# A change to a kernel

A Trainium2 kernel in Tile. Each change is traced through the code before it is run; then its result is given, and at the end why.

## The inputs

From the reference program:

~~~python
D_MODEL = 1024
BATCH = 1
SEQ = 512
DEPTH = 2
DEC_BATCH = 8
DEC_SEQ = 4
PAST_LEN = 2048
PAGE_SIZE = 128
HEAD_DIM = 64
SWA_Q_HEADS = 8
SWA_KV_HEADS = 2
SWA_GROUP = SWA_Q_HEADS // SWA_KV_HEADS
WINDOW = 128
ROPE_THETA = 10000.0
GLA_HEADS = 4
GLA_DK = 64
GLA_DV = 128
GLA_LOWRANK = 16
GLA_GATE_TEMP = 16.0
GLA_CHUNK = 64
MEM_LEN = 256
XA_HEADS = 4
XA_HEAD_DIM = 128
XA_W = XA_HEADS * XA_HEAD_DIM
D_FF = 2816
EPS = 1e-6
SWA_Q_W = SWA_Q_HEADS * HEAD_DIM
SWA_KV_W = SWA_KV_HEADS * HEAD_DIM
GLA_K_W = GLA_HEADS * GLA_DK
GLA_V_W = GLA_HEADS * GLA_DV
MIX_W = SWA_Q_W + GLA_V_W
_IN_WIDTHS = (SWA_Q_W, SWA_KV_W, SWA_KV_W, GLA_K_W, GLA_K_W, GLA_V_W, GLA_V_W, GLA_LOWRANK)
IN_W = sum(_IN_WIDTHS)
IN_SPLITS = tuple(int(s) for s in np.cumsum(_IN_WIDTHS)[:-1])
kernel_name = "hymba_swa_gla_macaron_memxattn_step"
~~~

The reference program's inputs, by name, type and shape:

~~~text
x_prompt: float32 [1, 512, 1024]
x_sample: float32 [8, 4, 1024]
cache_swa_k: float32 [2, 8, 128, 2, 64]
cache_swa_v: float32 [2, 8, 128, 2, 64]
state_gla: float32 [2, 8, 4, 64, 128]
cache_mem_k: float32 [2, 8, 256, 4, 128]
cache_mem_v: float32 [2, 8, 256, 4, 128]
mem_prompt: float32 [1, 256, 1024]
ffn1_norm: float32 [2, 1024]
ffn1_wg: float32 [2, 1024, 2816]
ffn1_wu: float32 [2, 1024, 2816]
ffn1_wd: float32 [2, 2816, 1024]
mix_norm: float32 [2, 1024]
w_in: float32 [2, 1024, 2320]
swa_q_norm: float32 [2, 64]
swa_k_norm: float32 [2, 64]
swa_sinks: float32 [2, 8]
gla_w_gate: float32 [2, 16, 256]
gla_b_gate: float32 [2, 256]
gla_out_norm: float32 [2, 128]
w_out: float32 [2, 1024, 1024]
xa_norm: float32 [2, 1024]
mem_norm: float32 [2, 1024]
xa_wq: float32 [2, 1024, 512]
xa_wk: float32 [2, 1024, 512]
xa_wv: float32 [2, 1024, 512]
xa_q_norm: float32 [2, 128]
xa_k_norm: float32 [2, 128]
xa_wo: float32 [2, 512, 1024]
ffn2_norm: float32 [2, 1024]
ffn2_wg: float32 [2, 1024, 2816]
ffn2_wu: float32 [2, 1024, 2816]
ffn2_wd: float32 [2, 2816, 1024]
~~~

## The kernel

This version passes the check below. Parts that the changes do not touch are left out, as marked.

~~~python
from contextlib import ExitStack, contextmanager, nullcontext
import concourse.bass as bass
import concourse.tile as tile
from concourse import mybir
from concourse._compat import with_exitstack
F32 = mybir.dt.float32
F32R = mybir.dt.float32r
U32 = mybir.dt.uint32
AF = mybir.ActivationFunctionType
ALU = mybir.AluOpType
AX = mybir.AxisListType
PSUM = bass.MemoryType.PSUM
L = 2
D = 1024
KB = 8
T = 512
NB = 8
NT = 4
S = NB * NT
N = T + S
HN = N // 2
FF = 22
CHUNKS = [2, 4, 4, 4, 4, 4]
MEM = 256
SL_GU1, SL_DN1, SL_IN, SL_OUT = 0, 44, 66, 84
SL_XK, SL_XV, SL_XQ, SL_XO = 92, 96, 100, 104
SL_GU2, SL_DN2, NSL = 108, 152, 174
C_G1, C_GM, C_GX, C_G2, C_GMEM = 0, 8, 16, 24, 32
C_QN, C_KN, C_ON, C_XQN, C_XKN, C_BG, C_SK, C_SKS, NC = 40, 41, 42, 43, 44, 45, 47, 55, 56
K_COS, K_SIN, K_RST, K_ID = 0, 544, 1088, 1632
K_MC, K_MP, K_NEG, K_SMP, K_BAT = 1760, 1888, 2016, 2144, 2464
K_SUM, K_ROW, K_HQ, K_HX, M_PRV, M_GLA, M_GLS, K_END = 2472, 2536, 2792, 2800, 2804, 2932, 3060, 3092
TOK = (0, 128, 256, 384, N - 128)
BUFS = {"big": 9, "raw": 3, "hi": 3, "lo": 2, "u": 3, "r": 1}
ATT = {"cache": 2, "z": 6, "s": 5, "pt": 5}
FFN = {"z": 2, "e": 4, "sum": 2, "hs": 3, "ls": 3, "hd": 2, "ld": 2, "t": 3}
PLAIN = (3, 3)
MIX = (
    "rot 0, gate, key 0, query 1, value 2, query 0, key 1, qdecay 1, value 3, kdecay 1, value 3, kdecay 1, kdecay "
    "0, sv, value 2, value 0, rot 0, kdecay 0, qdecay 0, value 1, value 0, value 1, gla 0, gla 1, glas, gla 0, "
    "gla 1, gla 2, rot 1, gla 0, gla 2, glas, rot 2, gla 1, gated 0, gla 3, rot 2, rot 1, rot 3, gla 2, rot 4, "
# ... lines 42 to 48 left out
CROSS = (
# ... lines 50 to 54 left out
def run(order, steps):
    live = {}
    for step in order.split(", "):
        if step not in live:
            name, *args = step.split()
            live[step] = steps[name](*map(int, args))
        if live[step] is not None:
            next(live[step], None)
    assert all(next(g, 0) == 0 for g in live.values() if g is not None)
# ... lines 64 to 89 left out
):
    nc = tc.nc
    act, dve, pe, pool = nc.scalar, nc.vector, nc.tensor, nc.gpsimd
    cst = ctx.enter_context(tc.tile_pool(name="cst", bufs=1))
    bigp = ctx.enter_context(tc.tile_pool(name="big", bufs=BUFS["big"]))
    wp = ctx.enter_context(tc.tile_pool(name="w", bufs=1))
    tp = ctx.enter_context(tc.tile_pool(name="tmp", bufs=1))
    smp = ctx.enter_context(tc.tile_pool(name="sm", bufs=4))
    pm = ctx.enter_context(tc.tile_pool(name="pm", bufs=2, space=PSUM))
    pa = ctx.enter_context(tc.tile_pool(name="pa", bufs=4, space=PSUM))
    def big(dt=F32):
        return bigp.tile([128, 4, N], dt, tag="big", name="big")
    lay, lasting, kc = None, {}, None
    km = cos = sin = rst = sum_q = sum_x = sum_k = neg = qbd = gbd = am = ams = None
    def tmp(tag, dt=F32):
        if tag in BUFS:
            return tp.tile([128, N], dt, tag=tag, bufs=BUFS[tag], name=tag)
        return lay.tile([128, N], dt, tag=tag, bufs=lasting[tag], name=tag)
    def cache():
        return lay.tile([128, 1024], F32, tag="cache", bufs=lasting["cache"], name="cache")
    @contextmanager
    def phase(name, bufs):
        nonlocal lay, lasting
        with tc.tile_pool(name=name, bufs=1, reuse_waits="tile") as lay:
            lasting = bufs
            yield
        lay = None
    def attention_tiles():
        nonlocal kc, km, cos, sin, rst, sum_q, sum_x, sum_k, neg, qbd, gbd, am, ams
        kc = lay.tile([128, K_END], F32, name="kc")
# ... lines 120 to 125 left out
        qbd = lay.tile([128, NB, 32], F32, name="qbd")
        gbd = lay.tile([128, 2, N], F32, name="gbd")
        am = [lay.tile([128, 4, 128], F32, name=f"am{i}") for i in range(2)]
        ams = lay.tile([32, 4, 32], F32, name="ams")
        for t in (*am, ams, gbd, qbd):
            pool.memset(t, 0.0)
    def psm():
        return pm.tile([128, 2, 512], F32, tag="pm", name="pm")
    def psa():
        return pa.tile([128, 512], F32, tag="pa", name="pa")
    def psp():
        return [psa(), psa()]
    def half_of(ps, h, n):
        return ps[h][:, :n] if isinstance(ps, list) else ps[:, h, :n]
    def hv(t):
        return t.rearrange("p (a n) -> p a n", a=2)
    fetched = []
    def load(l, i):
        raw = wp.tile([128, 1024], F32, tag="raw", bufs=BUFS["raw"], name="raw")
        fetched[:] = [nc.sync.dma_start(out=raw, in_=wts[l, i]).ins]
        return raw
    xt = [cst.tile([128, N], F32, name=f"x{m}") for m in range(KB)]
    col = cst.tile([128, L, NC], F32, name="col")
# ... lines 149 to 154 left out
    ident = cst.tile([128, 128], F32, name="ident")
    nc.sync.dma_start(out=ident, in_=consts[:, K_ID:K_ID + 128])
    eps = cst.tile([128, 1], F32, name="eps")
    dve.memset(eps, 1e-6)
    spare = cst.tile([128, 1], F32, name="spare")
    act.activation(out=spare, in_=eps, func=AF.Square)
    nsink = cst.tile([128, L, 9], F32, name="nsink")
    dve.tensor_scalar(out=nsink, in0=col[:, :, C_SK:C_SK + 9], scalar1=-1.0, scalar2=None, op0=ALU.mult)
    ones = cst.tile([128, 128], F32, name="ones")
    pool.memset(ones, 1.0)
    warm = psa()
    for _ in range(14):
        pe.matmul(warm[:, 0:128], ones, ones, start=True, stop=True)
    one = ones[:, 0:1]
    def weights(l, i):
        raw = ready.pop(0) if ready else load(l, i)
        hi = wp.tile([128, 1024], F32R, tag="hi", bufs=BUFS["hi"], name="hi")
        lo = wp.tile([128, 1024], F32R, tag="lo", bufs=BUFS["lo"], name="lo")
        act.copy(out=hi, in_=raw)
        dve.tensor_tensor(out=lo, in0=raw, in1=hi.bitcast(F32), op=ALU.subtract)
        return hi, lo
    def split(src, hi, lo):
        act.copy(out=hi, in_=src)
        dve.tensor_tensor(out=lo, in0=src, in1=hi.bitcast(F32), op=ALU.subtract)
    def product(ps, terms, first=False, cuts=None):
        if first:
            steps = [q for wh, wl, xh, xl in terms for q in ((wh, xh), (wh, xl), (wl, xh))]
        else:
            steps = [q for wh, _, xh, xl in terms for q in ((wh, xh), (wh, xl))]
            steps += [(wl, xh) for _, wl, xh, _ in terms]
        for i, (w, x) in enumerate(steps):
            for h, s in enumerate(cuts or halves()):
                if s is not None:
                    pe.matmul(half_of(ps, h, s.stop - s.start), w, x[:, s], start=i == 0, stop=i == len(steps) - 1)
    def rows(n=5):
        return smp.tile([128, 2, n, 1], F32, tag="rows", bufs=3, name="rows")
    def by_token(ps, c, sq, cols):
        for b, t in enumerate(TOK):
            pe.matmul(ps[:, b, c:c + cols.shape[1]], sq[:, t:t + 128], cols, start=True, stop=True)
    def roots(rt, ps, inv):
        act.activation(out=rt[:, 0], in_=ps, func=AF.Sqrt, scale=inv, bias=eps)
        dve.reciprocal(out=rt[:, 0], in_=rt[:, 0])
        dve.tensor_tensor(out=rt[:, 1], in0=rt[:, 0], in1=rt[:, 0], op=ALU.mult)
    def inverse(parts, rt, inv, w, scale):
        n = rt.shape[2]
        v = smp.tile([128, 5, 8], F32, tag="inv", bufs=4, name="inv")[:, 0:n, 0:w]
        for b, ps in parts:
# ... lines 202 to 228 left out
    def by_row(v, w, mask):
        ps = psa()[:, 0:2 * w].rearrange("p (g h) -> p g h", g=2)
        for g in range(2):
            pe.matmul(
                ps[:, g, :], kc[:, K_ROW + 128 * g:K_ROW + 128 * g + 128], v[:, 4, 0:w], start=True, stop=True
            )
        f = smp.tile([128, 2, 9], F32, tag="byrow", bufs=2, name="byrow")
        dve.tensor_tensor(
            out=f[:, :, 0:w], in0=ps, in1=kc[:, mask:mask + w].unsqueeze(1).to_broadcast([128, 2, w]), op=ALU.mult
        )
        dve.tensor_reduce(out=f[:, :, 8:9], in_=f[:, :, 0:w], axis=AX.X, op=ALU.add)
        return f[:, :, 8]
    def spread_tokens(ps, tail, v):
        for b in range(4):
            pe.transpose(ps[:, b * 128:b * 128 + 128], v[:, b].to_broadcast([128, 128]), ident)
        pe.matmul(tail, v[:, 4].to_broadcast([128, 128]), ident[:, 96:128], start=True, stop=True)
    class Normed:
        def __init__(self, g):
            self.g = g
            self.hi, self.lo = [big(F32R), big(F32R)], [big(F32R), big(F32R)]
            self.th, self.tl = [], []
            self.acc = tmp("u")
            self.r = tmp("r")
            self.rt = rows()
        def operands(self, m):
            g = self.g[:, m:m + 1]
            hi, lo = self.hi[m // 4][:, m % 4, :], self.lo[m // 4][:, m % 4, :]
            act.activation(out=hi, in_=xt[m], func=AF.Copy, scale=g)
            dve.scalar_tensor_tensor(
                out=lo, in0=xt[m], scalar=g, in1=hi.bitcast(F32), op0=ALU.mult, op1=ALU.subtract
            )
# ... lines 260 to 275 left out
        def block(self, m):
            if m < KB - 2:
                self.operands(m)
                self.squares(m)
            else:
                self.squares(m)
                self.operands(m)
        def terms(self, hi, lo):
            out = []
            for k in range(KB):
                c = slice(k * 128, k * 128 + 128)
                out.append((hi[:, c], lo[:, c], self.hi[k // 4][:, k % 4, :], self.lo[k // 4][:, k % 4, :]))
            return out
        def sums(self, i):
            if i % 2 == 0:
                self.th.append(lay.tile([128, 2, 4, HN], F32R, tag="t", bufs=lasting["t"], name="t"))
                self.tl.append(
                    lay.tile([128, 2, 4, HN], F32R, tag="t", bufs=lasting["t"], name="t") if i == 0
                    else big(F32R).rearrange("p (i a) (b n) -> p i (a b) n", i=2, b=2)
                )
            w = lay.tile([128, 2, 4, HN], F32, tag="y", name="y")
# ... lines 297 to 308 left out
        def half(self, i, e, h):
            k = 2 * i + e
            s = slice(h * HN, h * HN + HN)
            return self.hi[k // 4][:, k % 4, s], self.lo[k // 4][:, k % 4, s]
        def sum(self, i, j):
            return self.th[i // 2][:, i % 2, j], self.tl[i // 2][:, i % 2, j]
        def scaled(self, ps, dst):
            if isinstance(ps, list):
                for h, s in enumerate(halves()):
                    dve.tensor_tensor(out=dst[:, s], in0=ps[h][:, :HN], in1=self.r[:, s], op=ALU.mult)
            else:
                dve.tensor_tensor(out=hv(dst), in0=ps[:, :, :HN], in1=hv(self.r), op=ALU.mult)
    def residual(ps, m, scale, nxt, cuts=None):
        if cuts is None:
            parts = [(hv(xt[m]), ps[:, :, :HN])]
        else:
            parts = [(xt[m][:, s], ps[:, h, :s.stop - s.start]) for h, s in enumerate(cuts)]
        for x, p in parts:
            if scale == 1.0:
                dve.tensor_tensor(out=x, in0=p, in1=x, op=ALU.add)
            else:
                dve.scalar_tensor_tensor(out=x, in0=p, scalar=scale, in1=x, op0=ALU.mult, op1=ALU.add)
        if nxt is not None:
            nxt.block(m)
    def halves():
        return [slice(0, HN), slice(HN, N)]
    def taken(ps, g, dst):
        sq = tmp("u")
        act.activation(out=hv(dst), in_=ps[:, :, :HN], func=AF.Copy, scale=g)
        act.activation(out=hv(sq), in_=ps[:, :, :HN], func=AF.Square)
        return sq
    def ffn(l, nx, gu, dn, nxt, late=False, aside=None):
        def up(f, hh, hl):
            g, u = psp() if f == 1 else psm(), psm()
            hi, lo = weights(l, gu + 2 * f)
# ... lines 344 to 356 left out
        def up_fast(f, hh, hl, fill):
# ... lines 358 to 361 left out
            hab, lab = (wp.tile([128, 4, 2, 128], F32R, tag=t, bufs=BUFS[t], name=t) for t in ("hi", "lo"))
            split(rg.rearrange("p (i e c) -> p i e c", e=2, c=128), hab, lab)
            def summed(p, q):
                t = lay.tile([128, 2, 4, 128], F32, tag="sum", bufs=lasting["sum"], name="sum")
                for e, (x, y) in enumerate((p, q)):
                    dve.tensor_tensor(out=t[:, e], in0=t[:, 0] if x is None else x, in1=y, op=ALU.add)
                h, o = (lay.tile([128, 2, 4, 128], F32R, tag=g, bufs=lasting[g], name=g) for g in ("hs", "ls"))
                split(t, h, o)
                return t, h, o
            t13, h13, l13 = summed((c, d), (a, c))
            t24, h24, l24 = summed((t13[:, 0], a), (None, b))
            hd, ld = (lay.tile([128, 4, 128], F32R, tag=g, bufs=lasting[g], name=g) for g in ("hd", "ld"))
            split(d, hd, ld)
            def part(ps, first, w, x):
                hi, lo, at = w
                steps = [(at(hi, i), y) for i in range(4) for y in x(i)] + [(at(lo, i), x(i)[0]) for i in range(4)]
                for i, (u, v) in enumerate(steps):
                    pe.matmul(ps, u, v, start=first and i == 0, stop=i == len(steps) - 1, skip_group_check=not first)
# ... lines 380 to 386 left out
            def extra():
                return lay.tile([128, HN], F32, tag="e", bufs=lasting["e"], name="e")
# ... lines 389 to 448 left out
        for _ in down(*prev, nxt):
            pass
    def swa_scores(l, n, w, qt, kt, fq):
# ... lines 452 to 459 left out
        ps = psm().rearrange("p e (j k) -> p j e k", j=2)
# ... lines 461 to 477 left out
        sm = smp.tile([128, 4, 4], F32, tag="sm", name="sm")
# ... lines 479 to 506 left out
    def swa_values(n, pts, vtok, ah, al):
        o = psa()
        for w in range(2):
            for i, p in enumerate(pts[w]):
                for kv in range(2):
                    rows = slice(64 * kv, 64 * kv + 64)
                    pe.matmul(
                        o[rows, 256 * w:256 * w + 256], vtok[:, n - i, rows],
                        p.rearrange("p (j e q) -> p e j q", j=2, e=2)[:, kv], start=i == 0, stop=i == len(pts[w]) - 1,
                    )
        q = slice(n * 128, n * 128 + 128)
        split(o.rearrange("p (j k) -> p j k", j=4), ah[:, :, q], al[:, :, q])
    def swa_sample(l, qt, kt, fq, vs, ah, al):
# ... lines 520 to 530 left out
        ps = psa()[:, :320].rearrange("p (g k) -> p g k", g=2)
# ... lines 532 to 543 left out
        dve.tensor_tensor(
            out=s, in0=ps, in1=kc[:, K_SMP:K_SMP + 320].rearrange("p (g k) -> p g k", g=2), op=ALU.add
        )
        yield 1
        sm = smp.tile([128, 4, 4], F32, tag="sm", name="sm")
# ... lines 549 to 557 left out
        act.activation(out=es, in_=nm, func=AF.Exp, bias=col[:, l, C_SKS:C_SKS + 1])
        dve.tensor_tensor(out=su, in0=su, in1=es, op=ALU.add)
        dve.reciprocal(out=su, in_=su)
        dve.tensor_tensor(out=s, in0=s, in1=su.unsqueeze(2).to_broadcast([128, 2, 160]), op=ALU.mult)
# ... lines 562 to 566 left out
        pts = tmp("pt")
        act.copy(out=pts[:, 0:256], in_=pt[:, 0:256])
        act.copy(out=pts[0:32, 256:512], in_=pt[0:32, 256:512])
        yield 1
        o = psa()
        pe.matmul(o[:, 0:256], vs, pts[0:32, 256:512], start=True, stop=False)
        for b in range(NB):
            pe.matmul(
                o[:, 32 * b:32 * b + 32], vch[:, b * 128:b * 128 + 128], pts[:, 32 * b:32 * b + 32],
                start=False, stop=b == NB - 1,
            )
        ov = o[:, 0:256].rearrange("p (b v j t) -> p v j b t", b=NB, v=2, j=4)
        for kv in range(2):
            rows = slice(64 * kv, 64 * kv + 64)
            split(
                ov[rows, kv],
                ah[rows, :, T:N].rearrange("p j (b t) -> p j b t", t=NT),
                al[rows, :, T:N].rearrange("p j (b t) -> p j b t", t=NT),
            )
    def mixer(l, nx, nxt):
        with tc.issue_after(fetched[0]):
            nc.sync.dma_start(out=o_ks[l, :, 0:124, :], in_=ck[l, :, 4:128, :])
            nc.sync.dma_start(out=o_vs[l, :, 0:124, :], in_=cv[l, :, 4:128, :])
        wl = lay.tile([128, KB, 32], F32, tag="wlr", name="wlr")
        nc.sync.dma_start(out=wl, in_=wlr[l])
        wg = lay.tile([128, 256], F32, tag="w1", name="wgate")
        nc.sync.dma_start(out=wg, in_=wgate[l])
        dve.tensor_tensor(
            out=wl, in0=wl, in1=col[:, l, C_GM:C_GM + KB].unsqueeze(2).to_broadcast([128, KB, 32]), op=ALU.mult
        )
        def raw_block(i):
            hi, lo = weights(l, SL_IN + i)
            ps = psm()
            product(ps, nx.terms(hi, lo))
            return ps
        def block(i, dst):
            nx.scaled(raw_block(i), dst)
        qk = big()
        q_t, k_t = [qk[:, 0, :], qk[:, 1, :]], [qk[:, 2, :], qk[:, 3, :]]
        ktok = lay.tile([128, 4, 256], F32, tag="ktok", name="ktok")
        kst = lay.tile([32, 256], F32, tag="w1", name="kst")
        ends = lay.tile([128, 2, 16], F32, tag="ends", name="ends")
        def key(i):
            block(2 + i, k_t[i])
        def query(i):
            block(i, q_t[i])
        cum = []
        def gate():
            zl = tmp("z")
            for h in range(2):
                ps = psa()
                for i in range(2):
                    for g in range(4):
# ... lines 620 to 622 left out
                        )
                s = slice(h * HN, (h + 1) * HN)
                dve.tensor_tensor(out=zl[:, s], in0=ps[:, :HN], in1=nx.r[:, s], op=ALU.mult)
            for i in range(2):
                bg = col[:, l, C_BG + i:C_BG + i + 1]
                e, la = tmp("u"), tmp("z")
                for s in halves():
                    ps = psa()[:, :HN]
                    pe.matmul(ps, wg[:, i * 128:i * 128 + 128], zl[:, s], start=True, stop=True)
                    act.activation(out=e[:, s], in_=ps, func=AF.Abs, bias=bg)
                    dve.tensor_scalar(out=la[:, s], in0=ps, scalar1=bg, scalar2=0.0, op0=ALU.add, op1=ALU.min)
                act.activation(out=e, in_=e, func=AF.Exp, scale=-1.0)
                act.activation(out=e, in_=e, func=AF.Ln, bias=1.0)
                dve.tensor_tensor(out=la, in0=la, in1=e, op=ALU.subtract)
                c = lay.tile([128, N], F32, tag=f"cum{i}", name="cum")
                dve.tensor_tensor_scan(out=c, data0=rst, data1=la, initial=0.0, op0=ALU.mult, op1=ALU.add)
                cum.append(c)
        vg = big()
        vgt = vg.rearrange("p a b -> p (a b)")[:, 0:2048].rearrange("p (n h c) -> p n h c", n=4, h=4)
        vgs = lay.tile([32, 4, 128], F32, tag="vgs", name="vgs")
        def value(h):
            z = tmp("z")
            block(4 + h, z)
            yield 1
            ps = psa()
            for n in range(4):
                pe.transpose(ps[:, n * 128:n * 128 + 128], z[:, n * 128:n * 128 + 128], ident)
            act.copy(out=vgt[:, :, h, :], in_=ps.rearrange("p (n c) -> p n c", n=4))
            ps = psa()
            pe.transpose(ps[0:32, 0:128], z[:, T:N], ident)
            act.copy(out=vgs[:, h, :], in_=ps[0:32, 0:128])
        def query_decay(i):
            e = tmp("u")
            act.activation(out=e, in_=cum[i], func=AF.Exp, scale=1.0 / 16)
            dve.scalar_tensor_tensor(out=q_t[i], in0=q_t[i], scalar=0.125, in1=e, op0=ALU.mult, op1=ALU.mult)
        def key_decay(i):
            e, d = tmp("u"), tmp("u")
            c = cum[i]
            cp, cs = c[:, 0:T].rearrange("p (c t) -> p c t", t=64), c[:, T:N].rearrange("p (c t) -> p c t", t=NT)
            dve.tensor_tensor(
                out=d[:, 0:T].rearrange("p (c t) -> p c t", t=64), in0=cp,
                in1=cp[:, :, 63:64].to_broadcast([128, 8, 64]), op=ALU.subtract,
            )
            dve.tensor_tensor(
                out=d[:, T:N].rearrange("p (c t) -> p c t", t=NT), in0=cs,
                in1=cs[:, :, NT - 1:NT].to_broadcast([128, NB, NT]), op=ALU.subtract,
            )
            act.activation(out=d, in_=d, func=AF.Exp, scale=-1.0 / 16)
            act.activation(out=ends[:, i, 0:8].unsqueeze(2), in_=cp[:, :, 63:64], func=AF.Exp, scale=1.0 / 16)
            act.activation(out=ends[:, i, 8:16].unsqueeze(2), in_=cs[:, :, NT - 1:NT], func=AF.Exp, scale=1.0 / 16)
            dve.tensor_tensor(out=d, in0=d, in1=k_t[i], op=ALU.mult)
            act.activation(out=e, in_=c, func=AF.Exp, scale=-1.0 / 16)
            dve.tensor_tensor(out=k_t[i], in0=k_t[i], in1=e, op=ALU.mult)
            yield 1
            ps = psa()
            for n in range(4):
                pe.transpose(ps[:, n * 128:n * 128 + 128], d[:, n * 128:n * 128 + 128], ident)
            act.copy(out=ktok[:, :, i * 128:i * 128 + 128], in_=ps.rearrange("p (n c) -> p n c", n=4))
            ps = psa()
            pe.transpose(ps[0:32, 0:128], d[:, T:N], ident)
            act.copy(out=kst[:, i * 128:i * 128 + 128], in_=ps[0:32, 0:128])
        bt = big()
        gain = col[:, l, C_ON:C_ON + 1]
        def normed(os, c0):
            sm = smp.tile([128, 4, 4], F32, tag="sm", name="sm")
            su = sm[:, 0, :]
            z = tmp("z")[:, 0:T].rearrange("p (i e v) -> p e i v", e=2, i=2)
            for e in range(2):
                for i in range(2):
                    act.activation(
                        out=z[:, e, i, :], in_=os[e][:, i, :], func=AF.Square,
                        accum_out=su[:, 2 * i + e:2 * i + e + 1],
                    )
            act.activation(out=su, in_=su, func=AF.Sqrt, scale=1.0 / 128, bias=eps)
            dve.reciprocal(out=su, in_=su)
            f = su.rearrange("p (i e) -> p e i", e=2)
            for e in range(2):
                dve.tensor_tensor(
                    out=z[:, e], in0=os[e], in1=f[:, e].unsqueeze(2).to_broadcast([128, 2, 128]), op=ALU.mult
                )
            ps = psa().rearrange("p (h t) -> p h t", h=4)
            for h in range(4):
                pe.transpose(ps[:, h, :], z[:, h % 2, h // 2, :], ident)
            act.activation(out=bt[:, :, c0:c0 + 128], in_=ps, func=AF.Copy, scale=gain)
        held = {"st": None}
        def gla_prompt(n):
            st = held["st"]
            c0 = n * 128
            a = am[n % 2]
            halves2 = [slice(0, 64), slice(64, 128)]
            pss = [psa()[:, 0:256].rearrange("p (i t) -> p i t", i=2) for _ in range(2)]
            for i in range(2):
                for ps, rows in zip(pss, halves2):
                    pe.matmul(ps[:, i, :], k_t[i][rows, c0:c0 + 128], q_t[i][rows, c0:c0 + 128], start=True, stop=True)
            for e, ps in enumerate(pss):
                dve.copy_predicated(
                    out=a[:, 2 * e:2 * e + 2, :],
                    mask=km[:, M_GLA:M_GLA + 128].unsqueeze(1).to_broadcast([128, 2, 128]), data=ps,
                )
            states = []
            ups = [psa()[:, 0:256].rearrange("p (i v) -> p i v", i=2) for _ in range(2)]
            for i in range(2):
                for up, tok in zip(ups, halves2):
                    for e, rows in enumerate(halves2):
                        h = 2 * i + e
                        pe.matmul(
                            up[rows, i, :], ktok[tok, n, 64 * h:64 * h + 64], vgt[tok, n, h, :],
                            start=True, stop=True,
                        )
            for c, up in enumerate(ups):
                states.append(st)
                new = lay.tile([128, 2, 128], F32, tag="state", bufs=3, name="state")
                if st is None:
                    dve.tensor_copy(out=new, in_=up)
                else:
                    for i in range(2):
                        dve.scalar_tensor_tensor(
                            out=new[:, i, :], in0=st[:, i, :], scalar=ends[:, i, 2 * n + c:2 * n + c + 1],
                            in1=up[:, i, :], op0=ALU.mult, op1=ALU.add,
                        )
                st = new
            held["st"] = st
            if n == 3:
                nc.sync.dma_start(out=o_sp[l].rearrange("(i h) d v -> (h d) i v", i=2), in_=st)
            yield 1
            os = [psa()[:, 0:256].rearrange("p (i v) -> p i v", i=2) for _ in range(2)]
            for i in range(2):
                for e, o in enumerate(os):
                    if n > 0:
                        pe.matmul(o[:, i, :], a[:, 2 * e + i, :], vgt[:, n, 2 * i + e, :], start=True, stop=False)
                    else:
                        for c, tok in enumerate(halves2):
                            pe.matmul(
                                o[tok, i, :], a[:, 2 * e + i, tok], vgt[:, n, 2 * i + e, :],
                                start=True, stop=c == 0, tile_position=(0, 64 * c),
                            )
                for c, tok in enumerate(halves2):
                    for e, o in enumerate(os):
                        if states[c] is not None:
                            pe.matmul(
                                o[tok, i, :], q_t[i][halves2[e], c0 + 64 * c:c0 + 64 * c + 64],
                                states[c][halves2[e], i, :], start=False, stop=True, tile_position=(64 * e, 64 * c),
                            )
            yield 1
            normed(os, c0)
        def gla_sample():
            sv = s0[l].rearrange("b (i h) d v -> (h d) b i v", i=2)
            st0 = []
            for g in range(2):
                t = cache().rearrange("p (b i v) -> p b i v", b=4, i=2)
                for i in range(2):
                    nc.sync.dma_start(out=t[:, :, i, :], in_=sv[:, 4 * g:4 * g + 4, i, :])
                st0.append(t)
            for i in range(2):
                for e in range(2):
                    rows = slice(64 * e, 64 * e + 64)
                    act.copy(
                        out=gbd[rows, i, :].rearrange("p (b c) -> p b c", b=NB)[:, :, 32 * e:32 * e + 4],
                        in_=q_t[i][rows, T:N].rearrange("p (b t) -> p b t", t=NT),
                    )
            for e in range(2):
                rows = slice(64 * e, 64 * e + 64)
                ps = psa()[0:32, 0:64].rearrange("p (i t) -> p i t", i=2)
                for i in range(2):
                    pe.matmul(ps[:, i, :], k_t[i][rows, T:N], q_t[i][rows, T:N], start=True, stop=True)
                dve.copy_predicated(
                    out=ams[:, 2 * e:2 * e + 2, :],
                    mask=km[0:32, M_GLS:M_GLS + 32].unsqueeze(1).to_broadcast([32, 2, 32]), data=ps,
                )
            yield 1
            o = psa()[:, 0:128]
            for h in range(4):
                r = slice(32 * h, 32 * h + 32)
                pe.matmul(
                    o[r, :], ams[:, 2 * (h % 2) + h // 2, :], vgs[:, h, :], start=True, stop=False,
                    tile_position=(0, 32 * h),
                )
            for b in range(NB):
                for i in range(2):
                    pe.matmul(
                        o[64 * i:64 * i + 64, :], gbd[:, i, 64 * b:64 * b + 64], st0[b // 4][:, b % 4, i, :],
                        start=False, stop=b == NB - 1, tile_position=(0, 64 * i),
                    )
            yield 1
            sm = smp.tile([128, 4, 4], F32, tag="sm", name="sm")
            su = sm[:, 0, 0:1]
            z = tmp("z")[:, 0:128]
            act.activation(out=z, in_=o, func=AF.Square, accum_out=su)
            act.activation(out=su, in_=su, func=AF.Sqrt, scale=1.0 / 128, bias=eps)
            dve.reciprocal(out=su, in_=su)
            dve.tensor_scalar(out=z, in0=o, scalar1=su, scalar2=None, op0=ALU.mult)
            ps = psa()[:, 0:128]
            pe.transpose(ps, z, ident)
            act.activation(
                out=bt[:, :, T:N], in_=ps.rearrange("p (h t) -> p h t", h=4), func=AF.Copy, scale=gain
            )
            held["st0"] = st0
        def gla_states():
            st0 = held["st0"]
            osv = o_ss[l].rearrange("b (i h) d v -> (h d) b i v", i=2)
            for b in range(0, NB, 2):
                if b:
                    yield 1
                up = psa().rearrange("p (b i v) -> p b i v", b=2, i=2)
                for e in range(2):
                    kdm = lay.tile([32, 256], F32, tag="kdm", name="kdm")
                    dve.tensor_scalar(
                        out=kdm, in0=kst, scalar1=kc[0:32, K_BAT + b + e:K_BAT + b + e + 1], scalar2=None, op0=ALU.mult
                    )
                    for h in range(4):
                        rows = slice(64 * (h % 2), 64 * (h % 2) + 64)
                        pe.matmul(
                            up[rows, e, h // 2, :], kdm[:, 64 * h:64 * h + 64], vgs[:, h, :], start=True, stop=True
                        )
                for e in range(2):
                    for i in range(2):
                        t = st0[b // 4][:, (b + e) % 4, i, :]
                        dve.scalar_tensor_tensor(
                            out=t, in0=t, scalar=ends[:, i, 8 + b + e:9 + b + e], in1=up[:, e, i, :],
                            op0=ALU.mult, op1=ALU.add,
                        )
            for g in range(2):
                for i in range(2):
                    nc.sync.dma_start(out=osv[:, 4 * g:4 * g + 4, i, :], in_=st0[g][:, :, i, :])
        kt = lay.tile([128, N], F32, tag="kt", name="kt")
        qt = big()
        sqs = []
        def rotated(i):
            dst = kt if i == 0 else qt[:, i - 1, :]
            g = col[:, l, C_KN:C_KN + 1] if i == 0 else col[:, l, C_QN:C_QN + 1]
            sq = taken(raw_block(8 + i), g, dst)
            if i == 0:
# ... lines 855 to 861 left out
                for b in range(4):
                    pe.transpose(ks[:, b * 128:b * 128 + 128], kb[:, b, :], ident)
                pe.matmul(tail, kb[:, 4, :], ident[:, 96:128], start=True, stop=True)
            else:
                sqs.append(sq)
            yield 1
            t = tmp("z")
            for p in range(4):
                nc.sync.dma_start(out=t[32 * p:32 * p + 32, :], in_=dst[32 * (p ^ 1):32 * (p ^ 1) + 32, :])
            dve.tensor_tensor(out=t, in0=t, in1=sin, op=ALU.mult)
            dve.tensor_tensor(out=dst, in0=dst, in1=cos, op=ALU.mult)
            dve.tensor_tensor(out=dst, in0=dst, in1=t, op=ALU.add)
            if i == 0:
                dve.tensor_tensor(out=kt[:, 0:T], in0=kt[:, 0:T], in1=ks, op=ALU.mult)
                dve.tensor_tensor(out=kt[:, T:N], in0=kt[:, T:N], in1=tail, op=ALU.mult)
        def query_factors():
            sums = [(b, t[:, :, :, 0:2]) for b, t in row_sums(sqs, sum_q)]
            yield 1
            held["fq"] = inverse(sums, nx.rt, 1.0 / 64, 8, 0.125)
        vtok = lay.tile([128, 4, 128], F32, tag="vtok", name="vtok")
        vks = lay.tile([32, 256], F32, tag="vks", name="vks")
        def swa_value():
# ... lines 884 to 887 left out
            for n in range(4):
                pe.transpose(ps[:, n * 128:n * 128 + 128], vt[:, n * 128:n * 128 + 128], ident)
            act.copy(out=vtok.rearrange("p a b -> p (a b)"), in_=ps)
            ps = psa()
            pe.transpose(ps[0:32, 0:128], vt[:, T:N], ident)
            pe.transpose(ps[0:32, 128:256], kt[:, T:N], ident)
            act.copy(out=vks, in_=ps[0:32, 0:256])
            nc.sync.dma_start(out=o_kp[l], in_=kt[:, T - 128:T])
            nc.sync.dma_start(out=o_vp[l], in_=vt[:, T - 128:T])
            for b in range(NB):
                nc.sync.dma_start(out=o_vs[l, b, 124:128, :], in_=vks[4 * b:4 * b + 4, 0:128])
                nc.sync.dma_start(out=o_ks[l, b, 124:128, :], in_=vks[4 * b:4 * b + 4, 128:256])
        ah, al, bh, bl = (big(F32R) for _ in range(4))
        def gated(h):
            z = tmp("z")
            block(14 + h, z)
            yield 1
            act.activation(out=z, in_=z, func=AF.Silu)
            dve.tensor_tensor(out=bt[:, h, :], in0=z, in1=bt[:, h, :], op=ALU.mult)
        def gated_parts():
            for h in range(4):
                if h:
                    yield 1
                split(bt[:, h, :], bh[:, h, :], bl[:, h, :])
        probs = {}
        def scores(n, w):
            probs[n, w] = yield from swa_scores(l, n, w, qt, kt, held["fq"])
        def values(n):
            swa_values(n, [probs[n, 0], probs[n, 1]], vtok, ah, al)
        def sample():
            yield from swa_sample(l, qt, kt, held["fq"], vks[:, 0:128], ah, al)
# ... lines 919 to 936 left out
    mrt = cst.tile([128, 2, 2, 1], F32, name="mrt")
    def memory_rows():
        acc = tmp("z")[:, 0:MEM]
        for q in range(2):
            mt = wp.tile([128, 1024], F32, tag="raw", bufs=BUFS["raw"], name="raw").rearrange("p (k s) -> p k s", k=4)
# ... lines 942 to 947 left out
        ps = psa()[:, 0:2].rearrange("p (c h) -> p c h", c=2)
# ... lines 949 to 956 left out
        ps = psm()
# ... lines 958 to 1018 left out
    XS = 128 ** -0.5
    def softmax(ps, n, dst, f):
        sm = smp.tile([128, 4, 4], F32, tag="sm", name="sm")
# ... lines 1022 to 1034 left out
    def turned(s):
        pt = psa()
        for e in range(2):
            for c in range(2):
                pe.transpose(pt[:, (2 * e + c) * 128:(2 * e + c + 1) * 128], s[:, e, c * 128:c * 128 + 128], ident)
        pts = tmp("pt")[:, 0:512]
        act.copy(out=pts, in_=pt)
        return pts
    def pair():
        return tmp("s")[:, 0:512].rearrange("p (e s) -> p e s", e=2)
# ... lines 1045 to 1048 left out
        def outs():
            if "o" not in held:
                held["o"] = big(F32R), big(F32R)
            return held["o"]
        def keys():
            kv, mhl = yield from memory_keys(l)
            held.update(
                kv=kv, mhl=mhl, mk=kv[:, 0:1024].rearrange("p (h s) -> p h s", h=4),
                mv=kv[:, 1024:2048].rearrange("p (c w) -> p c w", c=2),
            )
        def query(h):
            hi, lo = weights(l, SL_XQ + h)
            ps = psm()
            product(ps, nx.terms(hi, lo))
            sqs.append(taken(ps, col[:, l, C_XQN:C_XQN + 1], qn[:, h, :]))
        def factors():
            sums = [(b, t[:, :, :, 0]) for b, t in row_sums(sqs, sum_x)]
            yield 1
            held["fq"] = inverse(sums, nx.rt, 1.0 / 128, 4, XS)
        def mvalues():
            yield from memory_values(l, held["kv"], held["mhl"])
        def spaced():
            xbd = cache().rearrange("p (h b c) -> p h b c", h=4, b=NB)
            pool.memset(xbd, 0.0)
            for h in range(4):
                act.copy(out=xbd[:, h, :, 4 * h:4 * h + 4], in_=qn[:, h, T:N].rearrange("p (b t) -> p b t", t=NT))
            held["xbd"] = xbd
        def streamed(src, **how):
            t = big().rearrange("p a b -> p (a b)")[:, 0:2048]
            t = t.rearrange("p (b u v) -> p b u v", b=2, **how)
            nc.sync.dma_start(out=t, in_=src)
            return t
        def scores(n):
            ps = psm().rearrange("p a (e s) -> p (a e) s", e=2)
            for h in range(4):
                pe.matmul(ps[:, h, :], qn[:, h, 128 * n:128 * n + 128], held["mk"][:, h, :], start=True, stop=True)
            held["p", n] = [pair(), pair()]
            yield 1
            softmax(ps, 4, held["p", n], held["fq"][:, n, :])
        def turn(n):
            held["t", n] = [turned(held["p", n][0])]
            yield 1
            held["t", n].append(turned(held["p", n][1]))
# ... lines 1092 to 1143 left out
        def sample_turn():
            held["sturn"] = turned(held["ss"])
        def terms(w, i):
            hi, lo = w
            oh, ol = outs()
            return [
                (hi[:, (2 * k + i) * 128:(2 * k + i + 1) * 128],
                 lo[:, (2 * k + i) * 128:(2 * k + i + 1) * 128], oh[:, k, :], ol[:, k, :])
                for k in range(4)
            ]
        a, b = slice(0, 256), slice(256, N)
        def first():
            held["w"] = weights(l, SL_XO)
            for i in range(2):
                early.append(psm())
                product(early[i], terms(held["w"], i), cuts=(a, None))
        def rest():
            for i in range(2):
                product(early[i], terms(held["w"], i), cuts=(None, b))
                residual(early[i], i, 1.0, nxt, cuts=(a, b))
        def output(q):
            w = weights(l, SL_XO + q)
            for i in range(2):
                ps = psm()
                product(ps, terms(w, i))
                residual(ps, 2 * q + i, 1.0, nxt)
# ... lines 1170 to 1187 left out
    for m in range(KB):
        nc.sync.dma_start(out=o_x[:, m, :], in_=xt[m])
_OUTS = [
    (128, KB, N), (L, 128, 128), (L, 128, 128), (L, 4, 64, 128), (L, 128, 4, MEM), (L, MEM, 512),
    (L, NB, 128, 128), (L, NB, 128, 128), (L, NB, 4, 64, 128),
]
def _constants(np):
    half = 32
    inv = (10000.0 ** (-np.arange(half) / half)).astype(np.float32)
    pos = np.concatenate([np.arange(T), np.tile(2048 + np.arange(NT), NB)]).astype(np.float32)
    ang = (inv[:, None] * pos[None, :]).astype(np.float64)
    c, s = np.cos(ang), np.sin(ang)
    k = np.zeros((128, K_END), np.float32)
    k[:, K_COS:K_COS + N] = np.concatenate([c, c, c, c])
    k[:, K_SIN:K_SIN + N] = np.concatenate([-s, s, -s, s])
    tok = np.arange(N)
    k[:, K_RST:K_RST + N] = np.where(tok < T, tok % 64 != 0, (tok - T) % NT != 0)
    k[:, K_ID:K_ID + 128] = np.eye(128)
    p = np.arange(128)
    for e in range(2):
        k[64 * e:64 * e + 64, K_SUM + e] = 1.0
    k[:, K_SUM + 32] = 1.0
    r = p % 32
    for h in range(8):
        k[:, K_HQ + h] = (r // 16 == h % 2) & (r % 16 // 4 == h // 2)
    for h in range(4):
        k[:, K_HX + h] = r // 4 == h
    for b in range(NB):
        for t in range(NT):
            k[96 + NT * b + t, K_ROW + 128 * (b // 4):K_ROW + 128 * (b // 4) + 128] = (p // 32 == b % 4) & (p % NT == t)
    k[:, K_MC:K_MC + 128] = p[:, None] <= p[None, :]
    k[:, K_MP:K_MP + 128] = p[:, None] > p[None, :]
    k[:, K_NEG:K_NEG + 128] = -1e30
    r, b4 = p % 32 % NT, p // 32
    for g in range(2):
        o = K_SMP + 160 * g
        k[:, o:o + 128] = np.where(p[None, :] > r[:, None], 0.0, -1e30)
        n = np.arange(S)
        ok = (n[None, :] // NT == 4 * g + b4[:, None]) & (n[None, :] % NT <= r[:, None])
        k[:, o + 128:o + 160] = np.where(ok, 0.0, -1e30)
    k[:S, K_BAT:K_BAT + NB] = np.arange(S)[:, None] // NT == np.arange(NB)[None, :]
    k[:, M_PRV:M_PRV + 128] = p[None, :] > p[:, None]
    k[:, M_GLA:M_GLA + 128] = (p[:, None] // 64 == p[None, :] // 64) & (p[:, None] <= p[None, :])
    n = np.arange(S)
    k[:S, M_GLS:M_GLS + S] = (n[:, None] // NT == n[None, :] // NT) & (n[:, None] <= n[None, :])
    return k
def _arrays(np, x):
    f = np.float32
    toks = np.concatenate([x["x_prompt"].reshape(T, D), x["x_sample"].reshape(S, D)], axis=0)
    out = {"x0": toks.T.reshape(KB, 128, N).transpose(1, 0, 2)}
    head_cols = np.concatenate(
        [np.concatenate([np.arange(64 * j, 64 * j + 64), np.arange(64 * (j + 4), 64 * (j + 4) + 64)]) for j in range(4)]
    )
    in_cols = np.concatenate([
        np.arange(768, 1792), np.arange(512, 640), head_cols, np.arange(640, 768), np.arange(1792, 2304),
    ])
    def by_rows(w):
        return w.reshape(w.shape[0] // 128, 128, w.shape[1])
    def wide(w):
        return by_rows(w).reshape(KB, 128, -1, 128).transpose(2, 1, 0, 3).reshape(-1, 128, 1024)
    def deep(w):
        n = w.shape[0] // 128
        return by_rows(w).reshape(n, 128, n, -1).transpose(2, 1, 0, 3).reshape(n, 128, 1024)
# ... lines 1251 to 1284 left out
    cols[:, :, C_SKS] = np.tile(np.repeat(x["swa_sinks"], NT, axis=1), (1, 4)).T
    out["cols"] = cols
    out["mem"] = x["mem_prompt"].reshape(MEM, KB, 128).transpose(2, 1, 0)
    out["ck_t"] = x["cache_swa_k"].reshape(L, NB, 128, 128).transpose(0, 3, 1, 2).reshape(L, 128, NB * 128)
    out["ck"] = x["cache_swa_k"].reshape(L, NB, 128, 128)
    out["cv"] = x["cache_swa_v"].reshape(L, NB, 128, 128)
    out["s0"] = x["state_gla"]
# ... lines 1292 to 1295 left out
def kernel(**inputs):
# ... lines 1297 to 1303 left out
    for name, a in _arrays(_np, {k: _np.asarray(v) for k, v in inputs.items()}).items():
        a = _np.ascontiguousarray(a)
        arrays[f"in_{name}_dram"] = a
        args.append(nc.dram_tensor(f"in_{name}_dram", a.shape, _mybir.dt.from_np(a.dtype), kind="ExternalInput").ap())
    for i, shape in enumerate(_OUTS):
        args.append(nc.dram_tensor(f"out_{i}_dram", shape, _mybir.dt.float32, kind="ExternalOutput").ap())
# ... lines 1310 to 1327 left out
~~~

## The check

Each version is built for the chip and then run in the instruction-level simulator with its race detector on. The run must end, and the outputs must be finite and agree with the reference within bounds. A version can fail by a data race, a semaphore race, a deadlock, NaN or inf, wrong values, a read of memory that it has not written, or a refusal by the build. The simulator fills memory that was never written with NaN and refuses most reads of bytes that still belong to an earlier tile. Tile gives a tile its slot at its first write; tiles of one tag take their slots in the order in which the code first writes them, while other ready work may be reordered; a deadlock over slots is found when the kernel is built. The race detector takes semaphore waits and drains, with what follows from them, as order. Queue order serves between TensorE's matmuls and transposes, except in the row-tile case below; on another engine it does not order a compute instruction's write after an earlier compute instruction's read, whatever the distance. It also counts as data races, when nothing orders them, two engines on one PSUM bank and 32-partition quadrant, reads included; two matmuls from different row tiles of one tiling mode into one bank and quadrant; and two Pool instructions in which different Q7 cores both read or both write the same 16 partitions, the cores being counted from each operand's start partition. A wait on an engine's compute instruction covers its earlier compute instructions. Most reads of SBUF or PSUM bytes last written under another tensor's name are refused, padding included.

## Change 1, to the kernel above

~~~diff
--- before.py
+++ after.py
@@ -28,8 +28,8 @@
 C_G1, C_GM, C_GX, C_G2, C_GMEM = 0, 8, 16, 24, 32
 C_QN, C_KN, C_ON, C_XQN, C_XKN, C_BG, C_SK, C_SKS, NC = 40, 41, 42, 43, 44, 45, 47, 55, 56
 K_COS, K_SIN, K_RST, K_ID = 0, 544, 1088, 1632
-K_MC, K_MP, K_NEG, K_SMP, K_BAT = 1760, 1888, 2016, 2144, 2464
-K_SUM, K_ROW, K_HQ, K_HX, M_PRV, M_GLA, M_GLS, K_END = 2472, 2536, 2792, 2800, 2804, 2932, 3060, 3092
+K_MC, K_MP, K_NEG, K_SMP = 1760, 1888, 2016, 2144
+K_SUM, K_ROW, K_HQ, K_HX, M_PRV, M_GLA, M_GLS, K_OWN, K_END = 2472, 2536, 2792, 2800, 2804, 2932, 3060, 3092, 3094
 TOK = (0, 128, 256, 384, N - 128)
 BUFS = {"big": 9, "raw": 3, "hi": 3, "lo": 2, "u": 3, "r": 1}
 ATT = {"cache": 2, "z": 6, "s": 5, "pt": 5}
@@ -604,7 +604,7 @@
         qk = big()
         q_t, k_t = [qk[:, 0, :], qk[:, 1, :]], [qk[:, 2, :], qk[:, 3, :]]
         ktok = lay.tile([128, 4, 256], F32, tag="ktok", name="ktok")
-        kst = lay.tile([32, 256], F32, tag="w1", name="kst")
+        kst = lay.tile([128, 256], F32, tag="w1", name="kst")
         ends = lay.tile([128, 2, 16], F32, tag="ends", name="ends")
         def key(i):
             block(2 + i, k_t[i])
@@ -639,7 +639,7 @@
                 cum.append(c)
         vg = big()
         vgt = vg.rearrange("p a b -> p (a b)")[:, 0:2048].rearrange("p (n h c) -> p n h c", n=4, h=4)
-        vgs = lay.tile([32, 4, 128], F32, tag="vgs", name="vgs")
+        vgs = lay.tile([128, 4, 128], F32, tag="vgs", name="vgs")
         def value(h):
             z = tmp("z")
             block(4 + h, z)
@@ -650,7 +650,7 @@
             act.copy(out=vgt[:, :, h, :], in_=ps.rearrange("p (n c) -> p n c", n=4))
             ps = psa()
             pe.transpose(ps[0:32, 0:128], z[:, T:N], ident)
-            act.copy(out=vgs[:, h, :], in_=ps[0:32, 0:128])
+            act.copy(out=vgs[0:32, h, :], in_=ps[0:32, 0:128])
         def query_decay(i):
             e = tmp("u")
             act.activation(out=e, in_=cum[i], func=AF.Exp, scale=1.0 / 16)
@@ -680,7 +680,7 @@
             act.copy(out=ktok[:, :, i * 128:i * 128 + 128], in_=ps.rearrange("p (n c) -> p n c", n=4))
             ps = psa()
             pe.transpose(ps[0:32, 0:128], d[:, T:N], ident)
-            act.copy(out=kst[:, i * 128:i * 128 + 128], in_=ps[0:32, 0:128])
+            act.copy(out=kst[0:32, i * 128:i * 128 + 128], in_=ps[0:32, 0:128])
         bt = big()
         gain = col[:, l, C_ON:C_ON + 1]
         def normed(os, c0):
@@ -768,6 +768,10 @@
         def gla_sample():
             sv = s0[l].rearrange("b (i h) d v -> (h d) b i v", i=2)
             st0 = []
+            for j in range(1, 4):
+                own = slice(32 * j, 32 * j + 32)
+                nc.sync.dma_start(out=kst[own, :], in_=kst[0:32, :])
+                nc.sync.dma_start(out=vgs[own, :, :], in_=vgs[0:32, :, :])
             for g in range(2):
                 t = cache().rearrange("p (b i v) -> p b i v", b=4, i=2)
                 for i in range(2):
@@ -794,7 +798,7 @@
             for h in range(4):
                 r = slice(32 * h, 32 * h + 32)
                 pe.matmul(
-                    o[r, :], ams[:, 2 * (h % 2) + h // 2, :], vgs[:, h, :], start=True, stop=False,
+                    o[r, :], ams[:, 2 * (h % 2) + h // 2, :], vgs[0:32, h, :], start=True, stop=False,
                     tile_position=(0, 32 * h),
                 )
             for b in range(NB):
@@ -820,27 +824,34 @@
         def gla_states():
             st0 = held["st0"]
             osv = o_ss[l].rearrange("b (i h) d v -> (h d) b i v", i=2)
-            for b in range(0, NB, 2):
-                if b:
+            z = tmp("z")
+            kdm = [z[:, 256 * g:256 * g + 256] for g in range(2)]
+            for g in range(2):
+                dve.tensor_scalar(
+                    out=kdm[g], in0=kst, scalar1=kc[:, K_OWN + g:K_OWN + g + 1], scalar2=None, op0=ALU.mult
+                )
+            for j0 in (0, 2):
+                if j0:
                     yield 1
-                up = psa().rearrange("p (b i v) -> p b i v", b=2, i=2)
-                for e in range(2):
-                    kdm = lay.tile([32, 256], F32, tag="kdm", name="kdm")
-                    dve.tensor_scalar(
-                        out=kdm, in0=kst, scalar1=kc[0:32, K_BAT + b + e:K_BAT + b + e + 1], scalar2=None, op0=ALU.mult
-                    )
-                    for h in range(4):
-                        rows = slice(64 * (h % 2), 64 * (h % 2) + 64)
-                        pe.matmul(
-                            up[rows, e, h // 2, :], kdm[:, 64 * h:64 * h + 64], vgs[:, h, :], start=True, stop=True
-                        )
-                for e in range(2):
+                up = [psa().rearrange("p (g i v) -> p g i v", g=2, i=2) for _ in range(2)]
+                for g in range(2):
                     for i in range(2):
-                        t = st0[b // 4][:, (b + e) % 4, i, :]
-                        dve.scalar_tensor_tensor(
-                            out=t, in0=t, scalar=ends[:, i, 8 + b + e:9 + b + e], in1=up[:, e, i, :],
-                            op0=ALU.mult, op1=ALU.add,
-                        )
+                        for j, u in enumerate(up, start=j0):
+                            own = slice(32 * j, 32 * j + 32)
+                            for e in range(2):
+                                h = 2 * i + e
+                                pe.matmul(
+                                    u[64 * e:64 * e + 64, g, i, :], kdm[g][own, 64 * h:64 * h + 64], vgs[own, h, :],
+                                    start=True, stop=True,
+                                )
+                for j, u in enumerate(up, start=j0):
+                    for g in range(2):
+                        for i in range(2):
+                            t = st0[g][:, j, i, :]
+                            b = 8 + 4 * g + j
+                            dve.scalar_tensor_tensor(
+                                out=t, in0=t, scalar=ends[:, i, b:b + 1], in1=u[:, g, i, :], op0=ALU.mult, op1=ALU.add
+                            )
             for g in range(2):
                 for i in range(2):
                     nc.sync.dma_start(out=osv[:, 4 * g:4 * g + 4, i, :], in_=st0[g][:, :, i, :])
@@ -1225,7 +1236,8 @@
         n = np.arange(S)
         ok = (n[None, :] // NT == 4 * g + b4[:, None]) & (n[None, :] % NT <= r[:, None])
         k[:, o + 128:o + 160] = np.where(ok, 0.0, -1e30)
-    k[:S, K_BAT:K_BAT + NB] = np.arange(S)[:, None] // NT == np.arange(NB)[None, :]
+    for g in range(2):
+        k[:, K_OWN + g] = p % 32 // NT == 4 * g + p // 32
     k[:, M_PRV:M_PRV + 128] = p[None, :] > p[:, None]
     k[:, M_GLA:M_GLA + 128] = (p[:, None] // 64 == p[None, :] // 64) & (p[:, None] <= p[None, :])
     n = np.arange(S)
~~~

### Trace

1. The diff, hunk by hunk.
   - Constants: `K_BAT` is dropped, `K_OWN` = 3092 is added (two columns), and `K_END` becomes 3094.
   - `kst` goes from [32, 256] to [128, 256], tag `w1`.
   - `vgs` goes from [32, 4, 128] to [128, 4, 128]. Copies into `vgs` and `kst` are restricted to `0:32`.
   - `gla_sample`: six added DMAs copy rows 0:32 of both tiles to rows 32j; its `vgs` matmul operand becomes `vgs[0:32, h, :]`.
   - `gla_states`: one `z` tile holds two masked key blocks, two `psa` banks serve each j pair, and there is one yield in place of three. Tag `kdm` is gone.
   - `_constants`: `K_OWN` columns replace `K_BAT`.

2. Constants. `M_GLS` takes 3060 to 3092, so `K_OWN` starts where it ends, and 3092 and 3093 lie below `K_END`. `K_SUM` stays at 2472; columns 2464 to 2471 remain zero. No printed line still names `K_BAT`. `attention_tiles`, which loads `kc` and makes `km`, is left out in part; the printed tile is `[128, K_END]`. `k[:, K_OWN + g]` gets one value per partition.

3. Space. An SBUF tile of 32 partitions reserves its bytes on all 128, so `kst` and `vgs` do not grow. `kc` grows by 8 bytes, and the removed `kdm` tag gave back 1024 bytes. No further sum is needed.

4. Who writes `kst` and `vgs` before the full-height reads? `tensor_scalar(out=kdm[g], in0=kst, ...)` reads 128 rows by 256 columns. Rows 0:32 come from `act.copy(out=kst[0:32, i * 128:...])` for i = 0, 1. Rows 32:64, 64:96 and 96:128 come from the DMAs at j = 1, 2, 3, under the same tile name. `vgs` is filled likewise, for four heads. `wg`, the earlier `w1` occupant, is last read in `gate`. Every byte is covered.

5. Are the sources complete when the copies are traced? In the printed part of `MIX`, each of `value 0` to `value 3`, `kdecay 0` and `kdecay 1` appears twice before the first `glas`. Their second pieces hold the `act.copy` lines. The DMAs are therefore traced after the writers, and Tile draws the read-after-write edges with semaphores. The dependency of `kdm` on the DMAs is a full-completion wait, which is what the Trainium skill's DMA page demands. Source and destination rows are disjoint, and dim 0 alone steps partitions.

6. Mask values. For p = 32j + n, `K_OWN + g` is 1 when n // 4 == 4g + j. At j = 0, g = 0, tokens 0 to 3 survive (batch 0); at j = 1, g = 1, tokens 20 to 23 (batch 5); at j = 3, g = 1, tokens 28 to 31 (batch 7). Since `kst[own]` copies the 32 sample tokens, `kdm[g][own]` holds the keys of batch 4g + j and zeros.

7. The loop. At j0 = 0, `up` has banks for j = 0 and 1; at j0 = 2, for j = 2 and 3. `h = 2 * i + e`: i = 0, e = 1 gives h = 1, output rows 64:128, key columns 64:128. i = 1, e = 0 gives h = 2, rows 0:64, columns 128:192. That is the former mapping of h % 2 to rows and h // 2 to i. The update takes `st0[g][:, j, i, :]` and `ends` column 8 + 4g + j. At g = 1, j = 3 that is column 15, the last. The state decays and receives its own batch's outer product.

8. Row tiles and banks. Operands at partitions 32j make four different row tiles, and the Trainium skill's PSUM page says that two row tiles writing one bank and quadrant collide. Do any share one? `up` is `[psa().rearrange(...) for _ in range(2)]`, each a whole 2 KiB bank, and `zip`-like enumeration sends j only to `u = up[j - j0]`. Every matmul in one bank therefore has one row tile; e changes the column tile only. The second pair gets fresh `psa` tiles, whose slots are released after their DVE reads. A collision is excluded by the one-bank-per-j allocation.

9. Flags. Every matmul writes a distinct region with `start=True, stop=True`; nothing accumulates, so clearing a quadrant's bits destroys no sum. DVE reads `u` after all its writes in trace order, with a Tile wait at bank level.

10. Legality. `kdm[g][own]` and `vgs[own]` both start at 32j, including 96. The Trainium skill's TensorE page allows tile rows 0/32/64/96 matching the operand start. No `tile_position` is passed; the code already leaves row 64 to the builder in the `k_t[i][rows, ...]` matmuls. Derivation at 96 is not shown by a printed line, and the skill page allows the position, so a small doubt stays. Output start 0 or 64 with 64 columns is aligned. The DVE operands of `tensor_scalar` start in quadrant 0 alike.

11. The new `z` tile. Its columns 0:512 are written before they are read; 512:544 are never read. It lives across the yield, occupying one of six slots. Does this close a cycle? Its last readers are second-piece matmuls needing `kdm`, `vgs` and two `psa` slots. `psa` holders such as the `os` pairs are released by `normed`, which needs a `z`. Four `gated` tiles, this one and one transient make six, `vt` of `swa_value` not counted. The rest of `MIX` is left out, so this count comes from the printed generators rather than a trace. Ready ACT and DVE reads may be reordered ahead, so a holder can drain.

12. Yields. The steps map is left out. If the order string still names the states step four times, `next(live[step], None)` makes the surplus calls harmless, and the closing assertion sees an exhausted generator give 0. The second piece comes earlier now, but `held["st0"]` is set only at the end of `gla_sample`, after its matmuls read the old state. Tile orders the in-place updates behind those reads, and the output DMAs behind the updates.

13. Weighing. Values, coverage and banks close on printed lines. Remaining risks are the derived row position 96 and the extra `z` slot held over a yield. The riskiest access is the set of four-row-tile matmuls into `up`, closed by `u[64 * e:64 * e + 64, g, i, :]` with one `psa` bank for each j. The forecast is that the version passes.

Verdict before the run: it passes the check (chance of passing: 77 in 100).

### Result

The version passed the check.

## Why change 1 passed

A near version was refused by the build:

~~~text
ValueError: Not enough space for pool "attention" with 86.34375 kb per partition, max_allocated=0 in MemoryType.SB. There was 85.96875 kb per partition left
  Pool allocated at kernel.py:113
  line 1323, in kernel: decoder_kernel(tc, *args)
~~~

From that version to this one:

~~~diff
--- before.py
+++ after.py
@@ -825,7 +825,7 @@
             st0 = held["st0"]
             osv = o_ss[l].rearrange("b (i h) d v -> (h d) b i v", i=2)
-            kdm = []
+            z = tmp("z")
+            kdm = [z[:, 256 * g:256 * g + 256] for g in range(2)]
             for g in range(2):
-                kdm.append(lay.tile([128, 256], F32, tag="kdm", bufs=2, name="kdm"))
                 dve.tensor_scalar(
                     out=kdm[g], in0=kst, scalar1=kc[:, K_OWN + g:K_OWN + g + 1], scalar2=None, op0=ALU.mult
~~~

The tightest place is SBUF space in the pool "attention". A Bass tile of 32 partitions still reserves its bytes on all 128, so widening `kst` and `vgs` costs nothing; `kc` gains two columns, 8 bytes. What remains is where the two masked key blocks live.

The near version made `lay.tile([128, 256], F32, tag="kdm", bufs=2, name="kdm")`: two slots of 1024 bytes, 2 KiB. The kernel above had one slot of 1 KiB under that tag. The build asked for 86.34375 KiB with 85.96875 left, 0.375 KiB (384 bytes) too much.

The passing version writes `z = tmp("z")` and takes `z[:, 256 * g:256 * g + 256]`, 512 of its 544 columns. Tag "z" already has six slots in `ATT`, so no bytes are added and the 2 KiB go: 84.34375 KiB, 1.625 KiB spare by arithmetic. The deciding rule, from Tile and the message, is that a tag reserves its `bufs` slots at its largest tile, and the pool must fit.

The other exposed place is the four row tiles. Each j has its own `psa()` bank, and inside it all operands start at partition 32j, so two row tiles never meet in one bank. That split was kept in both versions; no run without it is shown.

On a chip. No chip run of this version is shown, and a pass in the simulator leaves that open.

The trace in hindsight. Two steps decided it. Step 3 found that the wider tiles reserve nothing new and that the dropped "kdm" tag returns 1024 bytes; step 11 saw that `z` occupies one of six existing slots. Step 8 closed the bank risk with one bank for each j. 

The slot count in step 11 rested on left-out lines of `MIX`, and step 12 rested on the left-out steps map. Step 10 left open whether the row position at partition 96 is derived without `tile_position`. The pass settles all three for the build and the simulator: no slot deadlock, a generator that ends, and an accepted row position.

To carry over. When a change keeps several copies of a scratch tile live in a nearly full pool, count its tag's `bufs` times tile bytes against the space left, and check whether it borrows a slot of an existing tag or adds its own.
